# A change to a kernel

A Trainium2 kernel in Tile. Each change is traced through the code before it is run; then its result is given, and at the end why.

## The inputs

From the reference program:

~~~python
D_MODEL = 2048
BATCH = 1
SEQ = 256
DEPTH = 2
ATTN_WIDTH = D_MODEL // 2
DIFF_HEAD_DIM = 64
DIFF_HEADS = ATTN_WIDTH // (2 * DIFF_HEAD_DIM)
S5_WIDTH = D_MODEL // 2
S5_GROUP = 16
S5_GROUPS = S5_WIDTH // S5_GROUP
S5_STATE = 64
IN_WIDTH = 3 * ATTN_WIDTH + S5_WIDTH
MIX_WIDTH = ATTN_WIDTH + S5_WIDTH
Q_BLOCK = 128
RWKV_HEAD = 64
RWKV_HEADS = D_MODEL // RWKV_HEAD
DECAY_LORA = 96
AAA_LORA = 96
GATE_LORA = 256
D_FF = -(-8 * D_MODEL // (3 * 256)) * 256
N_EVEN = (DEPTH + 1) // 2
N_ODD = DEPTH // 2
RMS_EPS = 1e-6
GN_EPS = 64e-5
F32 = jnp.float32
kernel_name = "hybrid_diffattn_s5_rwkv7_sandwich"
~~~

The reference program's inputs, by name, type and shape:

~~~text
x: float32 [1, 256, 2048]
norm_gains: float32 [2, 4, 2048]
ev_w_in: float32 [1, 2048, 4096]
ev_lambda_qk: float32 [1, 4, 64]
ev_attn_subln: float32 [1, 128]
ev_s5_lambda_re: float32 [1, 64, 64]
ev_s5_lambda_im: float32 [1, 64, 64]
ev_s5_log_dt: float32 [1, 64]
ev_s5_b_re: float32 [1, 64, 64, 16]
ev_s5_b_im: float32 [1, 64, 64, 16]
ev_s5_c_re: float32 [1, 64, 16, 64]
ev_s5_c_im: float32 [1, 64, 16, 64]
ev_s5_d: float32 [1, 64, 16]
ev_s5_w_glu: float32 [1, 1024, 1024]
ev_w_out: float32 [1, 2048, 2048]
od_mu: float32 [1, 6, 2048]
od_w_r: float32 [1, 2048, 2048]
od_w_k: float32 [1, 2048, 2048]
od_w_v: float32 [1, 2048, 2048]
od_w0: float32 [1, 2048]
od_w1: float32 [1, 2048, 96]
od_w2: float32 [1, 96, 2048]
od_a0: float32 [1, 2048]
od_a1: float32 [1, 2048, 96]
od_a2: float32 [1, 96, 2048]
od_g1: float32 [1, 2048, 256]
od_g2: float32 [1, 256, 2048]
od_k_k: float32 [1, 2048]
od_k_a: float32 [1, 2048]
od_r_k: float32 [1, 32, 64]
od_ln_w: float32 [1, 2048]
od_ln_b: float32 [1, 2048]
od_w_o: float32 [1, 2048, 2048]
ffn_w_gate: float32 [2, 2048, 5632]
ffn_w_up: float32 [2, 2048, 5632]
ffn_w_down: float32 [2, 5632, 2048]
~~~

## The kernel

This version passes the check below. Parts that the changes do not touch are left out, as marked.

~~~python
import math
from contextlib import ExitStack, contextmanager
import numpy as np
import concourse.bass as bass
import concourse.tile as tile
from concourse import mybir
F32 = mybir.dt.float32
F32R = mybir.dt.float32r
BF16 = mybir.dt.bfloat16
I32 = mybir.dt.int32
AF = mybir.ActivationFunctionType
ALU = mybir.AluOpType
PSUM = bass.MemoryType.PSUM
DRAM = bass.MemoryType.DRAM
P = 128
T = 256
DM = 2048
KD = DM // P
DFF = 5632
KF = DFF // P
CB = 8
NBLK = 6208
GP = 4
NG = 16 // GP
C = 64
NC_ = T // C
LC = 32
HP = 1000
# ... lines 29 to 43 left out
XP = 20000
# ... lines 45 to 47 left out
NW = DM // 512
NF = DFF // 512
LO, LW, LD = 10, 14, 12
TR = 6
PINNED = (mybir.EngineType.Activation, mybir.EngineType.DVE, mybir.EngineType.Pool)
# ... lines 53 to 117 left out
    at, off = {}, 0
    for n, a in parts:
        at[n] = (off, a.shape[1])
# ... lines 121 to 161 left out
def _pack_weights(order, i):
    w = {n: np.asarray(f(i), np.float32) for n, f in WEIGHTS.items()}
    out = np.zeros((NBLK // CB, P, CB, P), np.float32)
    for b, (n, k, m) in enumerate(order):
        s = w[n][k * P:(k + 1) * P, m * P:(m + 1) * P]
        out[b // CB, :s.shape[0], b % CB, :s.shape[1]] = s
    return out.reshape(NBLK // CB, P, CB * P)
class Prog:
    def __init__(self, ctx, tc, d, layouts, dbg=None, stop=99):
        self.tc, self.nc, self.d, self.lay = tc, tc.nc, d, layouts
        self.dbg_fn, self.stop = dbg, stop
        self.n = 0
        self.strict, self.xw = False, []
# ... lines 175 to 181 stand in the diff
        self.sp = E(tc.tile_pool(name="sp", bufs=2))
        self.psg = E(tc.tile_pool(name="psg", bufs=3, space=PSUM))
        self.psa = E(tc.tile_pool(name="psa", bufs=2, space=PSUM))
        self.psb = E(tc.tile_pool(name="psb", bufs=3, space=PSUM))
        self.dp = E(tc.tile_pool(name="dp", bufs=1, space=DRAM))
        self.order = []
        self.wcur = None
        with self.tc.high_priority(offset=50000):
# ... lines 190 to 212 left out
    def slot(self, tag, bufs, dt=F32, shape=None, pool=None):
        return (pool or self.pp).tile(shape or [P, 8, T], dt, tag=tag, name=self.nm(tag), bufs=bufs)
    def arr(self, tag, bufs, n, dt=F32, pool=None):
# ... lines 216 to 228 left out
    def tmp(self, tag, shape=None, dt=F32):
        shape = shape or [P, T]
        n = math.prod(shape[1:])
        tag = self.alias.get(tag, tag)
        bufs, kb = self.TMP[tag]
        assert n <= kb * 256, (tag, shape)
        return (self.sp if tag in ("n", "ts") else self.pp).tile(shape, dt, tag=tag, name=self.nm(tag), bufs=bufs)
    def pg(self):
        return self.psg.tile([P, 512], F32, tag="pg", name=self.nm("pg"))
    def pa(self):
        return self.psa.tile([P, 512], F32, tag="pa", name=self.nm("pa"))
    def pb(self):
        return self.psb.tile([P, 512], F32, tag="pb", name=self.nm("pb"))
    def mm(self, out, lhsT, rhs, start=True, stop=True):
        self.pe(self.nc.tensor.matmul(out, lhsT, rhs, start=start, stop=stop))
    def warm(self, n):
        if n:
            w, ps = self.ident.bitcast(BF16), self.pa()
            for _ in range(n):
                self.pe(self.nc.tensor.matmul(ps[:, :T], w[:, :P], w, start=True, stop=True))
    def pe(self, ins):
# ... lines 250 to 277 stand in the diff
                return [self.slot(*t, F32R, [P, CB * P]) for _ in range(2)]
# ... lines 279 to 285 stand in the diff
            nc.sync.dma_start(r, self.d["wst"][c])
            if raw:
                return (r,)
            if home is not None:
                h, l = self.home(home)
# ... lines 291 to 298 stand in the diff
        self.order.append((w, k, m))
        nc = self.nc
        if b % CB == 0:
            c = b // CB
            self.wcur = self.ahead.pop(c, None) or self.chunk_load(c, raw, pool=pool, home=home)
        assert len(self.wcur) == (1 if raw else 2)
        s = slice((b % CB) * P, (b % CB) * P + P)
        return tuple(t[:, s] for t in self.wcur)
    def blocks(self, w, k, m, n=4, pool=False, home=None):
        o = len(self.order) % CB * P
        assert o + n * P <= CB * P
        for i in range(n):
            self.block(w, k, m + i, pool=pool, home=home)
        return tuple(t[:, o:o + n * P] for t in self.wcur)
    def mmb(self, ps, w, k, m, zh, zl, start, stop):
        o = ps[:, :T]
        if zl is None:
# ... lines 316 to 321 left out
    def n_outer(self, w, m, zH, zL=None, ks=None, ps=None, mid=None):
        self.lab(w + str(m // 4))
        ps = self.pg() if ps is None else ps
        ks = list(ks if ks is not None else range(len(zH)))
# ... lines 326 to 330 left out
    def tile(self, w, m, zH, zL, ks=None):
        self.lab(w + str(m // 4))
        ps = self.pg()
        ks = list(ks if ks is not None else range(len(zH)))
# ... lines 335 to 339 left out
    def k_steps(self, wm, zH, zL=None, tags="gggaabbb"):
        pss = [getattr(self, "p" + tags[a])() for a in range(len(wm))]
# ... lines 342 to 347 left out
    def k_outer(self, wm, zH, zL=None):
        for pss in self.k_steps(wm, zH, zL):
            pass
        return pss
    def hi(self):
        return self.tc.high_priority(offset=HP)
    def split(self, h, l, src, scale=None, lag=False):
        nc = self.nc
        if scale is None:
            nc.scalar.copy(h, src)
        else:
            nc.scalar.activation(h, src, AF.Copy, scale=scale)
        def rest():
            if scale is None:
                nc.vector.tensor_tensor(l, src, h.bitcast(F32), op=ALU.subtract)
            else:
                nc.vector.scalar_tensor_tensor(l, src, scale, h.bitcast(F32), op0=ALU.mult, op1=ALU.subtract)
        if lag:
            return rest
        rest()
    def rms_bc(self, acc, eps=1e-6, half=False, col=None, warm=(0, 0, 0)):
        nc = self.nc
        ps = self.pb()
# ... lines 371 to 384 left out
        for f in sorted({1.0, half}, reverse=True) if half else []:
            R = self.tmp("n")
# ... lines 387 to 397 left out
    def rms(self, ss, eps=1e-6):
        v = self.nc.vector
        s, ms, r = (self.tmp("ts", [P, 1]) for _ in range(3))
        v.tensor_reduce(s, ss, axis=mybir.AxisListType.X, op=ALU.add)
# ... lines 402 to 404 left out
    def rms_two(self, ss, msx, eps=1e-6):
        v, gp = self.nc.vector, self.nc.gpsimd
        s = self.tmp("ts", [P, 3])
        ms, r0, a, b, r1 = (self.tmp("ts", [P, 1]) for _ in range(5))
        v.tensor_reduce(s, ss, axis=mybir.AxisListType.X, op=ALU.add)
# ... lines 410 to 417 left out
    def gain(self, l, j, k):
        o = (l * 4 + j) * 16 + k
        return self.gains[:, o:o + 1]
# ... lines 421 to 423 left out
        def add(self, src, last=False):
            p, nc = self.p, self.p.nc
            sq = p.tmp("n")
            nc.scalar.activation(sq, src, AF.Square)
            if self.cur and not last:
                nc.gpsimd.tensor_tensor(self.cur[0], self.cur[0], sq, op=ALU.add)
            else:
                self.cur.append(sq)
    def halves(self, slots):
        return [t.rearrange("p a b -> p (a b)") for t in slots]
    def load_x(self, src):
        x = self.halves([self.xslots() for _ in range(2)])
        for t in range(2):
            self.nc.sync.dma_start(x[t], src[t])
        return x
    def gain_row(self, l, j, c, n=512, tag="gr"):
        t = self.tmp(tag, [P, n])
        o = (3 * l + j - 1) * DM + c
        self.nc.sync.dma_start(t, self.d["cr"][:, o:o + n])
        return t
# ... lines 444 to 448 left out
    def wide(self, w, n, zH, zL, ks, pss, nb=4, hook=None, first=True, last=True):
        ks = list(ks)
        o = [ps[:, :nb * P] for ps in pss]
        for a, k in enumerate(ks):
            self.lab(w)
            W = self.blocks(w, k, n, nb)
# ... lines 455 to 459 left out
    def skew(self, w, zH, zL, steps, late, homes=(), post=None):
        held, homes = [], list(homes)
        def piece(t, a, W):
            k, n, o, f, e = steps[a]
            self.lab(w)
            self.wmm(o[t], zH[k], zL[k], W, t, f, e)
            if e and post:
                post(t, n // 4, o[t])
        for a, (k, n, *_) in enumerate(steps):
            keep = a >= len(steps) - late
            home = homes.pop(0) if keep and homes and len(self.order) % CB == 0 else None
            self.lab(w)
            W = self.blocks(w, k, n, home=home)
            piece(0, a, W)
            yield 2
            if keep:
                held.append((a, W))
            else:
                piece(1, a, W)
                yield 2
# ... lines 480 to 493 stand in the diff
    def run(self, steps):
        for _ in steps:
            pass
    class Out:
        def __init__(self, p, m, l, j, n=NW, xs=None):
            self.p, self.m, self.l, self.j, self.xs, self.g = p, m, l, j, xs, {}
            self.ss = [p.sp.tile([P, 3, n], F32, tag=f"ss{t}", name=p.nm("ss"), bufs=1) for t in range(2)]
# ... lines 501 to 507 stand in the diff
                self.g[i] = p.gain_row(self.l, self.j, i * 512)
            g = self.g[i]
            ss, m = self.ss[t][:, :, i:i + 1], self.m[t][:, cs]
            junk = lambda: p.tmp("j", [P, 512])
            xt = None
            if self.xs is not None:
                xt = p.tmp("xt", [P, 512])
                nc.sync.dma_start(xt, self.xs[t][:, cs])
            with p.hi():
                if part is not None:
# ... lines 518 to 527 stand in the diff
    def flip(self, ps, src):
        for i in range(src.shape[1] // P):
            self.pe(self.nc.tensor.transpose(ps[:, i * P:(i + 1) * P], src[:, i * P:(i + 1) * P], self.ident))
    def half(self, tiles, k, n, t):
        return tiles[k // 8][:, k % 8:k % 8 + n, t * P:(t + 1) * P]
    def dram(self, shape):
        n = self.nm("dr")
        return self.dp.tile(shape, F32, tag=n, name=n)
    def evac_scaled(self, out, ps, R):
        with self.hi():
            self.nc.vector.tensor_tensor(out, ps, R, op=ALU.mult)
# ... lines 539 to 572 left out
    def sincos(self, x, n):
# ... lines 574 to 580 left out
        rest = 2 * math.pi - c1
# ... lines 582 to 591 left out
        ps, pc = self.sm(n), self.sm(n)
# ... lines 593 to 598 left out
        v.scalar_tensor_tensor(s, ps, 1.0, q, op0=ALU.add, op1=ALU.mult)
# ... lines 600 to 606 left out
        for _ in range(2):
            s2, c2_, ss = self.sm(n), self.sm(n), self.sm(n)
# ... lines 609 to 633 left out
        return self.tc.high_priority(offset=MID)
    def even(self):
        nc, v, gp = self.nc, self.nc.vector, self.nc.gpsimd
        with self.phase("ev"):
# ... lines 638 to 646 left out
            zH, zL = self.arr("Z", 4, 16, F32R), self.arr("Z", 4, 16, F32R)
# ... lines 648 to 653 left out
            _, R, R8 = self.rms_bc(acc.cur, half=0.125, col=r2)
# ... lines 655 to 668 left out
            def s5():
                S = [S0, self.s5_tables(cf, 1)]
# ... lines 671 to 681 left out
            def att():
                for h in range(8):
                    yield from until(lambda: len(st["qk"]) > h and st["vn"] > h // 4)
                    yield LA0
                    yield from self.attn(ce, lam, h, *st["qk"][h], st["v"][:, :, h % 4 * P:h % 4 * P + P], mH[h], mL[h], st)
                    st["att"] += 1
            def main():
                qk = {}
                for w, h in SEQ:
                    if w == "u":
                        ps = yield from self.tile("in", 24 + h, zH, zL)
                        self.evac_scaled(u[h], ps, R)
                        st["u"] += 1
                    elif w == "q":
                        q, k = self.tmp("q"), self.tmp("q")
                        ps = yield from self.tile("in", h, zH, zL)
                        self.evac_scaled(q, ps, R8)
                        ps = yield from self.tile("in", 8 + h, zH, zL)
                        self.evac_scaled(k, ps, R)
                        st["qk"].append((q, k))
                    else:
                        yield from self.values((zH, zL), 4 + h, None, "in", r2, lambda: until(lambda: st["pv"] >= 4 * h), st)
# ... lines 704 to 715 stand in the diff
                yield from first(12, 2)
                for m in range(8):
                    ps = yield from self.tile("glu", m, yH, yL)
                    with self.hi():
                        t, yg, o = self.tmp("t"), self.tmp("t"), self.tmp("t")
                        gp.tensor_tensor(yg, yH[m].bitcast(F32), yL[m].bitcast(F32), op=ALU.add)
                        nc.scalar.activation(t, ps, AF.Tanh, scale=0.5)
                        v.scalar_tensor_tensor(o, t, 1.0, yg, op0=ALU.add, op1=ALU.mult)
                        self.split(gH[m], gL[m], o, 0.5)
                yield from first(14, 2)
# ... lines 726 to 738 stand in the diff
            n = 0
            for d in main():
                n += d
                for side in sides:
                    while side[0] <= n:
                        side[0] = n + next(side[1], 1e9)
# ... lines 745 to 747 left out
    def s5_setup(self, ce):
# ... lines 749 to 751 left out
        keep = self.slot("k", 1, shape=[P, 7, n])
        lr, phi, mag, sn, cs, fr, fi = (keep[:, i] for i in range(7))
# ... lines 754 to 763 left out
        v.tensor_tensor(nre, mag, cs, op=ALU.mult)
# ... lines 765 to 778 left out
    def s5_tables(self, cf, qt):
        self.lab(f"s5t{qt}")
        nc, v, gp = self.nc, self.nc.vector, self.nc.gpsimd
        mag, sn, cs, fr, fi = cf
        NP = 8
        hs = slice(qt * NP, qt * NP + NP)
        S = self.slot("S", 2)
        flat = S.rearrange("p a b -> p (a b)")
        E = flat[:, 0:512].rearrange("p (j i s) -> p j i s", j=NP, i=2)
        M = flat[:, 512:1024].rearrange("p (j i s) -> p j i s", j=NP, i=2)
# ... lines 789 to 818 left out
        gp.tensor_tensor(g, gE, bc(mag, 2), op=ALU.mult)
        w = [self.tmp("s", [P, NP, LC]) for i in range(4)]
        gp.tensor_tensor(w[0], Ec, bc(fr, LC), op=ALU.mult)
        gp.tensor_tensor(w[1], Es, bc(fi, LC), op=ALU.mult)
        gp.tensor_tensor(w[2], Ec, bc(fi, LC), op=ALU.mult)
        gp.tensor_tensor(w[3], Es, bc(fr, LC), op=ALU.mult)
# ... lines 825 to 833 left out
    def s5_in(self, S, qt, u):
        self.lab(f"s5i{qt}")
        nc, v, gp = self.nc, self.nc.vector, self.nc.gpsimd
        NP, M = 8, S["M"]
        zsl = self.xslots if qt % 2 else self.mslots
        S["z"] = z = [zsl(shape=[P, 4, 2, NP, LC]) for _ in range(2)]
        for jj in range(NP):
# ... lines 841 to 851 left out
            for a in range(2):
                cs = slice(4 * a, 4 * a + 4)
# ... lines 854 to 856 left out
    def s5_scan(self, S, qt):
# ... lines 858 to 860 left out
        for c in range(8):
            zc = z[c // 4][:, c % 4]
            if c:
                last = z[(c - 1) // 4][:, (c - 1) % 4, :, :, LC - 1]
# ... lines 865 to 924 left out
    def attn(self, ce, lam, h, q, k, vt, oH, oL, st):
# ... lines 926 to 932 left out
        pss = [self.pa(), self.pa()]
# ... lines 934 to 938 left out
        for qt in range(2):
            nk = P * (qt + 1)
            sc = self.tmp("t2", [P, 2, T])
            mx, nm, ss, rs, r1 = (self.tmp("ts", [P, 2]) for _ in range(5))
# ... lines 943 to 967 left out
        st["pv"] += 1
        on = self.tmp("t")
        ms, mse, r2 = (self.tmp("ts", [P, 2]) for _ in range(3))
        for s in range(2):
            nc.scalar.activation(on[:, s * P:s * P + P], po[:, s * P:s * P + P], AF.Square, accum_out=ms[:, s:s + 1])
        v.tensor_scalar(mse, ms, 1.0 / 128, 1e-5, op0=ALU.mult, op1=ALU.add)
        nc.gpsimd.tensor_tensor(r2, mse, self.mhalf, op=ALU.pow)
        for s in range(2):
            nc.scalar.activation(on[:, s * P:s * P + P], po[:, s * P:s * P + P], AF.Copy, scale=r2[:, s:s + 1])
        yield LA3
        self.lab(f"att{h}")
        pt2 = self.pb()
        for s in range(2):
            self.pe(nc.tensor.transpose(pt2[:, s * P:s * P + P], on[:, s * P:s * P + P], self.ident))
        self.split(oH, oL, pt2[:, :T], sub8)
    def ffn(self, x, l, macc):
        nc, v, gp = self.nc, self.nc.vector, self.nc.gpsimd
# ... lines 985 to 994 stand in the diff
            sx = [self.sp.tile([P, NW], F32, tag=f"sx{t}", name=self.nm("sx"), bufs=1) for t in range(2)]
# ... lines 996 to 1012 stand in the diff
                    self.lab(gw)
# ... lines 1014 to 1031 stand in the diff
            some(0, 1)
            r0 = turn(1, 0, 4)
            add(1, 4, 4)
            r0()
            some(1, 0)
            r0 = turn(1, 4, 4)
            add(0, 8, 4)
            r0()
            self.fetch(4, base)
            some(1, 1)
            r0 = turn(0, 8, 4)
# ... lines 1043 to 1051 stand in the diff
            r0()
            r0 = turn(1, 12, 4)
            self.fetch(6, base)
            r0()
            self.fetch(7, base)
            for t in range(2):
                for q in range(NW):
                    nc.scalar.activation(self.tmp("j", [P, 512]), x[t][:, q * 512:(q + 1) * 512], AF.Square,
                                         accum_out=sx[t][:, q:q + 1])
            self.unpin()
            self.run(self.wide(gw, 0, zH, zL, range(12, KD), g, first=False))
            self.run(self.wide(uw, 0, zH, zL, range(KD), u))
            R, Rh, msx = [], [], []
            with self.hi():
                for t in range(2):
# ... lines 1067 to 1069 left out
                    R.append(r), Rh.append(h), msx.append(ms)
            xs = [self.dram([P, DM]) for _ in range(2)]
            for t in range(2):
                nc.sync.dma_start(xs[t][:], x[t])
            pH, pL, todo = [], [], []
# ... lines 1075 to 1086 left out
            def flips():
                while todo:
                    s, t, a = todo.pop(0)
                    self.lab("flips")
                    with self.hi():
                        ps = self.pa()
                        self.flip(ps, a)
                        ts = slice(t * P, t * P + P)
                        self.split(s[:, 0:4, ts], s[:, 4:8, ts], ps.rearrange("p (a b) -> p a b", b=P))
            pair(0, g, u)
            for i in range(1, NF):
                g, u = [self.pg(), self.pb()], [self.pg(), self.pb()]
                self.run(self.wide(gw, 4 * i, zH, zL, range(KD), g, hook=flips))
                self.run(self.wide(uw, 4 * i, zH, zL, range(KD), u, hook=flips))
# ... lines 1101 to 1103 left out
            out = Prog.Out(self, self.halves([self.mslots() for _ in range(2)]), l, 3, xs=None if l else xs)
            for n in range(NW - 1):
                o = [self.pg(), self.pb()]
# ... lines 1107 to 1113 stand in the diff
                if l:
                    self.R0.append(out.R(t))
                else:
# ... lines 1117 to 1124 stand in the diff
        w = self.tmp("n")[:, :2 * 6 * KD].rearrange("p (a i k) -> p a i k", a=2, k=KD)
        mu, mu1 = w[:, 0], w[:, 1]
        self.nc.sync.dma_start(mu, self.d["cm"].rearrange("p (i k) -> p i k", k=KD))
# ... lines 1128 to 1132 left out
    def rwkv(self, x, macc):
        nc, v, gp = self.nc, self.nc.vector, self.nc.gpsimd
        m, R0, R1 = macc.m, self.R0, self.R1
        self.rest = macc.rest
        with self.phase("od") as po:
            self.po = po
            with self.phase("odb"):
                xs = [self.dram([P, DM]) for _ in range(2)]
                co = {}
                vv = self.rwkv_keys(co, po, xs, x, m, R0, R1)
            with self.phase("odc"):
                self.alias = {"gr": "ft", "j": "T"}
                macc = self.rwkv_values(co, po, vv)
# ... lines 1146 to 1160 left out
        co.update(w0h=w0h, a0h=a0h, hka=hka, oka=oka, pc=pc)
# ... lines 1162 to 1174 left out
    def rwkv_keys(self, co, po, xs, x, m, R0, R1):
        nc, v, gp = self.nc, self.nc.vector, self.nc.gpsimd
# ... lines 1177 to 1189 left out
        def mix(j, HL, k):
            t = self.tmp("m")
            mix1(j, k, t)
            self.split(HL[0][k], HL[1][k], t)
        def mixes(j, tag="MA"):
# ... lines 1195 to 1198 left out
        mx = lambda: self.arr("MA", 4, 16, F32, po)
        rs = [[self.slot("MB", 4, F32R, pool=po) for _ in range(2)] for _ in range(2)]
        rr = tuple([s[k // 8][:, k % 8] for k in range(KD)] for s in rs)
        def norm(t, q, eng=None):
            cs = slice(q * 512, q * 512 + 512)
            xq, mq = x[t][:, cs], m[t][:, cs]
            with self.hi():
                v.scalar_tensor_tensor(xq, mq, R0[t], xq, op0=ALU.mult, op1=ALU.add)
                if eng:
                    eng.tensor_scalar(mq, xq, R1[t], None, op0=ALU.mult)
                else:
                    nc.scalar.activation(mq, xq, AF.Copy, scale=R1[t])
        def turn(t, q):
            self.lab("mix")
            with self.hi():
                ps = self.pb()
                self.flip(ps, m[t][:, q * 512:q * 512 + 512])
                k, b = 4 * q, t * P
                nc.scalar.copy(self.half(hs, k, 4, t), ps.rearrange("p (a b) -> p a b", b=P))
                w = self.slot("XI", 2, shape=[P, 2, 4, P], pool=po)
                t1, t2 = w[:, 0], w[:, 1]
                if t == 0:
                    gp.memset(t1[:, :, 0:1], 0.0)
                for i in range(4):
                    o, c = (t1[:, i], h[k + i][:, b - 1:b + P - 1]) if t else (t1[:, i, 1:], h[k + i][:, 0:P - 1])
                    nc.scalar.activation(o, c, AF.Copy, scale=mu[:, k + i:k + i + 1])
            return t, k, t1, t2
        def mix4(t, k, t1, t2):
            with self.hi():
# ... lines 1228 to 1230 left out
                return self.split(self.half(rs[0], k, 4, t), self.half(rs[1], k, 4, t), t2, lag=True)
        pss, W, base = [self.pg(), self.pg()], [], len(self.order) // CB
        def some(t, q):
            for k in range(4 * q, min(4 * q + 4, LW)):
                self.lab("wr")
                if t == 0:
# ... lines 1237 to 1248 stand in the diff
        l0()
        l0 = mix4(*w)
# ... lines 1251 to 1268 stand in the diff
        some(0, 3)
        w = turn(1, 1)
        l0()
        norm(1, 2)
        l0 = mix4(*w)
        some(1, 0)
        w = turn(1, 2)
        l0()
        norm(1, 3)
        l0 = mix4(*w)
        some(1, 1)
        w = turn(1, 3)
        l0()
        l0 = mix4(*w)
        self.fetch(7, base)
# ... lines 1284 to 1290 stand in the diff
                ps = self.pa()
                self.flip(ps, rt[t])
                d = self.tmp("ak", [P, 4, P])
                with self.hi():
                    nc.scalar.copy(d, ps.rearrange("p (a b) -> p a b", b=P))
                nc.sync.dma_start(r4[:, :, t * P:(t + 1) * P], d)
        self.run(self.wide("wr", 0, *rr, range(LW, KD), pss, first=False))
        rt = [self.tmp("ak", [P, 512]) for _ in range(2)]
        for t in range(2):
            with self.hi():
                nc.scalar.copy(rt[t], pss[t])
        self.strict = False
        for t in range(2):
            nc.sync.dma_start(xs[t][:], x[t])
        Rd = [r4[:, j] for j in range(4)] + [self.dram([P, T])[:] for _ in range(12)]
        def evac_r(j, ps):
            t = self.tmp("KR")
            with self.hi():
# ... lines 1309 to 1361 left out
        nc, v, gp = self.nc, self.nc.vector, self.nc.gpsimd
# ... lines 1363 to 1368 left out
        ps = self.pb()
# ... lines 1370 to 1381 left out
        nc.scalar.activation(iv, ld, AF.Exp, scale=-1.0)
# ... lines 1383 to 1386 left out
        nc.scalar.activation(kf, ta, AF.Identity, scale=col("hka"), bias=col("oka"))
# ... lines 1388 to 1393 left out
        ps = self.pb()
# ... lines 1395 to 1407 left out
        ps = self.n_outer("wk", j, *kk)
# ... lines 1409 to 1413 left out
        nc.scalar.activation(sq, k, AF.Square, scale=col("k_k"))
# ... lines 1415 to 1421 left out
        ps = self.pa()
# ... lines 1423 to 1438 left out
        ps = self.pa().rearrange("p (c h t) -> p c h t", c=NC_, h=2)
# ... lines 1440 to 1452 left out
        ps = self.pb()
# ... lines 1454 to 1476 left out
    def inverse2(self, co, po, hf, Td):
# ... lines 1478 to 1481 left out
        A, W = (self.slot("XI", 2, shape=[P, 2, 16, B], pool=po) for _ in range(2))
# ... lines 1483 to 1489 left out
        ps = self.pb()
# ... lines 1491 to 1497 left out
        ps = self.pb()
# ... lines 1499 to 1506 left out
    def values(self, vv, g, V, w="wv", col=None, wait=None, st=None):
        zH, zL = vv
        pss = [self.pg(), self.pg()]
        for k in range(KD):
            h, l = self.blocks(w, k, GP * g)
            for t in range(2):
                self.lab(f"{w}{g}")
                ts = slice(t * P, t * P + P)
                self.mm(pss[t], zH[k][:, ts], h, k == 0, False)
                self.mm(pss[t], zH[k][:, ts], l, False, False)
                self.mm(pss[t], zL[k][:, ts], h, False, k == KD - 1)
                yield 2
        if wait:
            yield from wait()
            st["v"] = V = self.slot("V", 1, shape=[P, 2, 512])
            st["vn"] += 1
        with self.hi():
            if col is not None:
                for t in range(2):
                    self.nc.scalar.activation(V[:, t], pss[t], AF.Copy, scale=col[:, t:t + 1])
            else:
                self.nc.scalar.copy(V[:, 0], pss[0])
                self.nc.vector.tensor_copy(V[:, 1], pss[1])
    def rwkv_values(self, co, po, vv):
        nc, v, gp = self.nc, self.nc.vector, self.nc.gpsimd
# ... lines 1532 to 1538 left out
        part = self.halves([self.xslots(), self.mslots()])
        V = [Vs[:, g % 2] for g in range(NG)]
# ... lines 1541 to 1560 left out
        late = []
        def end():
# ... lines 1563 to 1566 left out
        for s in range(NG * NC_):
# ... lines 1568 to 1576 left out
            while c == NC_ - 1 and g + 1 < NG and g + 1 not in have:
                fill(1)
            nxt = self.chunk(co, g, c, cur, nxt, fill, i2)
            if late and late[0][0] <= s - LAG:
                end()
            if c % 2:
                with self.mid():
                    late.append((s, self.finish(co, g, c // 2, Y, V[g], cur) + (oT[g],)))
            cur = nxt
        fill(FE)
        while late:
            end()
        fill(1000)
        out = Prog.Out(self, [self.halves([self.mslots()])[0], part[1]], 1, 1)
        self.run(self.wo(oT, NG - 1, part, out))
        self.strict = False
        return out
# ... lines 1594 to 1600 stand in the diff
                out.add(pss, n, part)
                continue
            with self.hi():
                for t in range(2):
                    if g == 0:
                        self.nc.scalar.copy(part[t][:, cs], pss[t])
                    else:
# ... lines 1608 to 1619 stand in the diff
        hf, NH, x0 = g // 2, 2 * GP, (g % 2) * 2 * GP
        hr = [slice(0, 64), slice(64, 128)]
        ix = lambda a: a.rearrange("p (x c) t -> p x c t", c=NC_)
        Tt = self.tmp("T", [C, NH, C])
        nc.sync.dma_start(Tt, ix(co["Tf"][hf])[:, x0:x0 + NH, c])
        CH = self.tmp("CH", [P, 2, GP, 2, C])
        nc.sync.dma_start(CH, co["CH"][g][:, c])
# ... lines 1627 to 1631 left out
        for h in range(2):
            nc.sync.dma_start(QB[hr[h], :, h], co["CH"][g][hr[h], c, 0, :, 1])
            nc.sync.dma_start(MV[hr[h], :, 0], ak[:, :, h])
            nc.scalar.copy(VB[hr[h], :, h], vs[:, :, h])
        ps = self.pa()
        for p in range(GP):
            self.mm(ps[:, p * P:(p + 1) * P], CH[:, 1, p].rearrange("p b t -> p (b t)"), QB[:, p].rearrange("p h t -> p (h t)"))
        MU = self.tmp("MU", [C, GP, 2, C])
        pv = ps.rearrange("p (j h t) -> p j h t", h=2, t=C)
# ... lines 1641 to 1662 left out
    def chunk(self, co, g, c, I, nxt, fill, i2):
# ... lines 1664 to 1666 left out
        S, CH, MU, uv, tk = co["S"], I["CH"], I["MU"], I["uv"], I["tk"]
        hd = lambda a: a.rearrange("p (x i) -> p x i", i=C)
        xs = [slice(x * C, x * C + C) for x in range(NH)]
        with self.mid():
# ... lines 1671 to 1678 left out
            gs = self.tmp("gs", [P, 512])
# ... lines 1680 to 1719 left out
        nc, v, gp = self.nc, self.nc.vector, self.nc.gpsimd
# ... lines 1721 to 1741 left out
    def finish2(self, co, g, t, Y, G, o):
        self.lab(f"fin{g}")
        nc, v = self.nc, self.nc.vector
        ps = self.pa()
# ... lines 1746 to 1748 left out
        ts = slice(t * P, t * P + P)
        zz = z.rearrange("p (j t) -> p j t", t=P)
        v.tensor_tensor(zz, ps.rearrange("p (j t) -> p j t", t=P), G, op=ALU.mult)
        self.split(o[:, 0:GP, ts], o[:, GP:2 * GP, ts], zz)
    def forward(self, out):
        macc = self.even()
        x = self.load_x([self.d["cx"][:, t * DM:(t + 1) * DM] for t in range(2)])
        x, macc = self.ffn(x, 0, macc)
        x, macc = self.rwkv(x, macc)
# ... lines 1758 to 1775 stand in the diff
    from concourse.bass_utils import run_bass_kernel_spmd
    inputs = {k: np.asarray(v) for k, v in inputs.items()}
    lays = {k: _layout(f, inputs) for k, f in CONST_SETS.items()}
# ... lines 1779 to 1784 left out
    d = {k: nc.dram_tensor(k, a.shape, F32, kind="ExternalInput").ap() for k, a in arrays.items()}
    d["wst"] = nc.dram_tensor("wst", (NBLK // CB, P, CB * P), F32, kind="ExternalInput").ap()
    out = nc.dram_tensor("out", (P, KD, T), F32, kind="ExternalOutput").ap()
    with tile.TileContext(nc, schedule_with_timeline_sim=True) as tc, ExitStack() as ctx:
        p = Prog(ctx, tc, d, {k: (l, a.shape[1]) for k, (a, l) in lays.items()})
        p.forward(out)
    assert len(p.order) == NBLK
    arrays["wst"] = _pack_weights(p.order, inputs)
# ... lines 1793 to 1795 left out
~~~

## The check

Each version is built for the chip and then run in the instruction-level simulator with its race detector on. The run must end, and the outputs must be finite and agree with the reference within bounds. A version can fail by a data race, a semaphore race, a deadlock, NaN or inf, wrong values, a read of memory that it has not written, or a refusal by the build. The simulator fills memory that was never written with NaN and refuses most reads of bytes that still belong to an earlier tile. Tile gives a tile its slot at its first write; tiles of one tag take their slots in the order in which the code first writes them, while other ready work may be reordered; a deadlock over slots is found when the kernel is built. The race detector takes semaphore waits and drains, with what follows from them, as order. Queue order serves between TensorE's matmuls and transposes, except in the row-tile case below; on another engine it does not order a compute instruction's write after an earlier compute instruction's read, whatever the distance. It also counts as data races, when nothing orders them, two engines on one PSUM bank and 32-partition quadrant, reads included; two matmuls from different row tiles of one tiling mode into one bank and quadrant; and two Pool instructions in which different Q7 cores both read or both write the same 16 partitions, the cores being counted from each operand's start partition. A wait on an engine's compute instruction covers its earlier compute instructions. Most reads of SBUF or PSUM bytes last written under another tensor's name are refused, padding included.

## Change 1, to the kernel above

~~~diff
--- before.py
+++ after.py
@@ -175,7 +175,7 @@
         self.ahead = {}
         self.alias = {}
         self.R0, self.R1 = [], []
-        self.mark, self.loose, self.gate = None, set(), {}
+        self.mark, self.gate = None, {}
         E = ctx.enter_context
         self.cp = E(tc.tile_pool(name="cp", bufs=1))
         self.wp = E(tc.tile_pool(name="wp", bufs=3))
@@ -250,28 +250,32 @@
         if self.strict:
             self.tc.keep_in_program_order(ins)
     def pin(self):
-        self.mark, self.loose, self.gate = self.nc.cur_bb.bb.instructions[-1], set(), {}
+        self.mark, self.late, self.spots, self.gate = self.nc.cur_bb.bb.instructions[-1], [], {}, {}
+    def due(self, n=0):
+        while len(self.late) > n:
+            self.spots.setdefault(self.nc.cur_bb.bb.instructions[-1].name, []).extend(self.late.pop(0))
     def unpin(self):
         traced = self.nc.cur_bb.bb.instructions
         start = next(k for k in reversed(range(len(traced))) if traced[k] is self.mark) + 1
+        moved = {i.name for a in self.spots.values() for i in a}
         last = {}
-        for i in traced[start:]:
-            if i.engine in PINNED and i.name not in self.loose:
-                if i.engine in last:
-                    self.after(i, last[i.engine])
-                last[i.engine] = i
+        for a in traced[start:]:
+            for i in ([] if a.name in moved else [a]) + self.spots.get(a.name, []):
+                if i.engine in PINNED:
+                    if i.engine in last:
+                        self.after(i, last[i.engine])
+                    last[i.engine] = i
+        assert not self.late
         self.mark, self.gate = None, last
     def after(self, i, j):
         self.tc.add_manual_dep(i, j.name, mybir.DependencyInfo(mybir.DependencyClass.NoSync, mybir.DependencyReason.DATA),
                                reason="order")
-    def gated(self, ins, loose=False):
+    def gated(self, ins):
         i = ins.ins
-        if loose:
-            self.loose.add(i.name)
-        elif self.mark is None and i.engine in self.gate:
+        if self.mark is None and i.engine in self.gate:
             self.after(i, self.gate[i.engine])
-    def fetch(self, i, base, home=None, loose=False):
-        self.ahead[base + i] = self.chunk_load(base + i, home=home, hp=XP if loose else HP, loose=loose)
+    def fetch(self, i, base, home=None):
+        self.ahead[base + i] = self.chunk_load(base + i, home=home)
     def home(self, t):
         if isinstance(t, tuple):
             if t[0] == "CH":
@@ -279,7 +283,7 @@
             t = self.slot(*t, F32R, pool=t[0] == "MA" and self.po or None)
         t = t.rearrange("p a b -> p (a b)")
         return [t[:, :CB * P], t[:, CB * P:]]
-    def chunk_load(self, c, raw=False, hp=None, pool=False, home=None, loose=False):
+    def chunk_load(self, c, raw=False, hp=None, pool=False, home=None):
         nc = self.nc
         with self.tc.high_priority(offset=HP if hp is None else hp):
             r = self.wp.tile([P, CB * P], F32, tag="wr", name=f"wr{c}")
@@ -291,8 +295,8 @@
             else:
                 h = self.wp.tile([P, CB * P], F32R, tag="wh", name=f"wh{c}")
                 l = self.wp.tile([P, CB * P], F32R, tag="wl", name=f"wl{c}")
-            self.gated(nc.scalar.copy(h, r), loose)
-            self.gated((nc.gpsimd if pool else nc.vector).tensor_tensor(l, r, h.bitcast(F32), op=ALU.subtract), loose)
+            self.gated(nc.scalar.copy(h, r))
+            self.gated((nc.gpsimd if pool else nc.vector).tensor_tensor(l, r, h.bitcast(F32), op=ALU.subtract))
             return (h, l)
     def block(self, w, k, m, raw=False, pool=False, home=None):
         b = len(self.order)
@@ -480,14 +484,15 @@
         for a, W in held:
             piece(1, a, W)
             yield 2
-    def seam(self, out, R, part=None):
+    def seam(self, out, R, part=None, x=None):
         def post(t, i, ps):
             if i == NW - 1 and t == 0:
                 self.pin()
-            n = len(self.nc.cur_bb.bb.instructions)
-            out.half(t, i, ps, part, i == NW - 1)
+            end = self.nc.cur_bb.bb.instructions[-1]
+            out.seam(t, i, ps, part and part(t, i), x)
             if t:
-                self.loose.update(a.name for a in self.nc.cur_bb.bb.instructions[n:])
+                traced = self.nc.cur_bb.bb.instructions
+                self.late.append(traced[next(k for k in reversed(range(len(traced))) if traced[k] is end) + 1:])
             elif i == NW - 1:
                 R(0)
         return post
@@ -501,7 +506,7 @@
         def add(self, pss, i, part=None):
             for t in range(2):
                 self.half(t, i, pss[t], part)
-        def half(self, t, i, ps, part=None, last=False):
+        def half(self, t, i, ps, part=None):
             p, nc, cs = self.p, self.p.nc, slice(i * 512, i * 512 + 512)
             v, gp = nc.vector, nc.gpsimd
             if i not in self.g:
@@ -518,10 +523,32 @@
                     v.tensor_tensor(m, ps, part[t][:, cs], op=ALU.add)
                     ps = m
                 nc.scalar.activation(junk(), ps, AF.Square, accum_out=ss[:, 0])
-                (gp if part is not None and not last else v).tensor_tensor(m, ps, g, op=ALU.mult)
+                (gp if part is not None else v).tensor_tensor(m, ps, g, op=ALU.mult)
                 if xt is not None:
                     v.scalar_tensor_tensor(xt, xt, 2.0, m, op0=ALU.mult, op1=ALU.mult, accum_out=ss[:, 1])
                     nc.scalar.activation(junk(), m, AF.Square, accum_out=ss[:, 2])
+        def ready(self, i):
+            with self.p.tc.high_priority(offset=XP):
+                self.g[i] = [self.p.gain_row(self.l, self.j, i * 512 + o, 256, "n") for o in (0, 256)]
+        def seam(self, t, i, ps, part=None, x=None):
+            p, nc, v, c = self.p, self.p.nc, self.p.nc.vector, i * 512
+            ss, m = self.ss[t][:, :, i:i + 1], self.m[t]
+            junk = lambda: p.pb()
+            with p.hi():
+                if part is not None:
+                    for o, a in part:
+                        v.tensor_tensor(m[:, c + o:c + o + a.shape[1]], ps[:, o:o + a.shape[1]], a, op=ALU.add)
+                    ps = m[:, c:c + 512]
+                if part is not None:
+                    nc.scalar.activation(junk(), ps, AF.Square, accum_out=ss[:, 0])
+                for o in (0, 256):
+                    v.tensor_tensor(m[:, c + o:c + o + 256], ps[:, o:o + 256], self.g[i][o // 256], op=ALU.mult)
+                if part is None:
+                    nc.scalar.activation(junk(), ps, AF.Square, accum_out=ss[:, 0])
+                if x is not None:
+                    v.scalar_tensor_tensor(junk(), x[t][:, c:c + 512], 2.0, m[:, c:c + 512], op0=ALU.mult, op1=ALU.mult,
+                                           accum_out=ss[:, 1])
+                    nc.scalar.activation(junk(), m[:, c:c + 512], AF.Square, accum_out=ss[:, 2])
         def R(self, t, msx=None):
             with self.p.hi():
                 return self.p.rms(self.ss[t][:, 0])[0] if msx is None else self.p.rms_two(self.ss[t], msx[t])
@@ -704,12 +731,17 @@
                 gH, gL = self.arr("Z", 4, 8, F32R), self.arr("Z", 4, 8, F32R)
                 part = self.halves([self.slot("Z", 4) for _ in range(2)])
                 yield from until(lambda: st["att"] >= OH)
+                tail = []
                 def first(n, nb=4):
                     pss = [self.pg(), self.pg()]
                     yield from self.wide("out", n, mH, mL, range(0, OH), pss, nb)
                     with self.hi():
                         for t in range(2):
-                            nc.scalar.copy(part[t][:, n * P:(n + nb) * P], pss[t][:, :nb * P])
+                            to = part[t][:, n * P:(n + nb) * P]
+                            if t and n >= 12:
+                                to = self.tmp("n")
+                                tail.append(to)
+                            nc.scalar.copy(to, pss[t][:, :nb * P])
                 for n in range(0, 12, 4):
                     yield from first(n)
                 yield from until(lambda: st["s5"] == 4)
@@ -726,13 +758,15 @@
                 yield from until(lambda: st["att"] == 8)
                 out = Prog.Out(self, self.halves([self.mslots() for _ in range(2)]), 0, 1)
                 ks = range(OH, 16)
+                out.ready(NW - 1)
                 for n in range(NW - 1):
                     pss = [self.pg(), self.pg()]
                     yield from self.wide("out", 4 * n, mH + gH, mL + gL, ks, pss)
                     out.add(pss, n, part)
+                rest = lambda t, i: [(0, tail[0]), (256, tail[1])] if t else [(0, part[0][:, 512 * i:512 * i + 512])]
                 pss = [self.pg(), self.pg()]
                 yield from self.skew("out", mH + gH, mL + gL, [(k, 4 * NW - 4, pss, k == OH, k == 15) for k in ks], LO,
-                                     [("S", 2), ("S", 2)], self.seam(out, lambda t: self.R0.append(out.R(t)), part))
+                                     [("S", 2), ("S", 2)], self.seam(out, lambda t: self.R0.append(out.R(t)), rest))
                 st["out"] = out
             sides = [[0, att()], [L0, s5()]]
             self.strict = STRICT
@@ -985,10 +1019,7 @@
         out, m, R0 = macc, macc.m, self.R0
         gw, uw, dw = f"gate{l}", f"up{l}", f"down{l}"
         with self.phase(f"ffn{l}"):
-            pa, gs = self.slot("PA", 4, F32R), []
-            for q in range(4):
-                with self.tc.high_priority(offset=XP):
-                    gs.append(self.gain_row(l, 2, q * 512, tag="e"))
+            pa, e = self.slot("PA", 4, F32R), self.tmp("e", [P, 512])
             sH, sL = ([self.slot("Z", 4, F32R) for _ in range(2)] for _ in range(2))
             zH, zL = ([s[k // 8][:, k % 8] for k in range(KD)] for s in (sH, sL))
             pb = self.slot("PB", 3, F32R)
@@ -996,17 +1027,18 @@
             self.strict = True
             def add(t, k, n):
                 cs = slice(k * P, (k + n) * P)
-                xp, xg = x[t][:, cs], m[t][:, cs]
                 with self.hi():
-                    v.scalar_tensor_tensor(xp, xg, R0[t], xp, op0=ALU.mult, op1=ALU.add)
-                    v.tensor_tensor(xg, xp, gs[k // 4][:, k % 4 * P:(k % 4 + n) * P], op=ALU.mult)
+                    v.scalar_tensor_tensor(x[t][:, cs], m[t][:, cs], R0[t], x[t][:, cs], op0=ALU.mult, op1=ALU.add)
             def turn(t, k, n):
                 self.lab("stage")
                 with self.hi():
-                    ps = self.pa()
-                    self.flip(ps, m[t][:, k * P:(k + n) * P])
-                    pv = ps[:, :n * P].rearrange("p (a b) -> p a b", b=P)
-                    return self.split(self.half(sH, k, n, t), self.half(sL, k, n, t), pv, lag=True)
+                    ps, z = self.pa(), self.tmp("e", [P, 512])
+                    self.flip(ps, x[t][:, k * P:(k + n) * P])
+                    for i in range(n):
+                        nc.scalar.activation(z[:, i * P:(i + 1) * P], ps[:, i * P:(i + 1) * P], AF.Copy,
+                                             scale=self.gain(l, 2, k + i))
+                    zv = z[:, :n * P].rearrange("p (a b) -> p a b", b=P)
+                    return self.split(self.half(sH, k, n, t), self.half(sL, k, n, t), zv, lag=True)
             g, u, W, base = [self.pg(), self.pb()], [self.pg(), self.pb()], [], len(self.order) // CB
             def some(t, q):
                 for k in range(4 * q, 4 * q + 4):
@@ -1014,18 +1046,21 @@
                     if t == 0:
                         W.append(self.blocks(gw, k, 0))
                     self.wmm(g[t], zH[k], zL[k], W[k], t, k == 0, False)
-            for i in range(2):
-                self.fetch(i, base, ("PC", 2), loose=True)
+            self.fetch(0, base, ("PC", 2))
             add(0, 0, 1)
             add(0, 1, 3)
             r0, r1 = turn(0, 0, 1), turn(0, 1, 3)
+            self.due(2)
             r0()
+            self.fetch(1, base, ("PC", 2))
             add(0, 4, 4)
             r1()
-            self.fetch(2, base)
+            self.due(1)
             some(0, 0)
             r0 = turn(0, 4, 4)
+            self.fetch(2, base)
             r0()
+            self.due()
             R0.append(out.R(1))
             self.fetch(3, base)
             add(1, 0, 4)
@@ -1043,9 +1078,9 @@
             add(1, 8, 4)
             r0()
             r0 = turn(1, 8, 4)
+            self.fetch(5, base)
             add(0, 12, 4)
             r0()
-            self.fetch(5, base)
             self.run(self.wide(gw, 0, zH, zL, range(8, 12), g, first=False, last=False))
             r0 = turn(0, 12, 4)
             add(1, 12, 4)
@@ -1107,7 +1142,9 @@
                 self.run(self.wide(dw, 4 * n, pH, pL, range(KF), o, hook=flips))
                 out.add(o, n)
             o = [self.pg(), self.pb()]
-            ks = [*range(20), *range(36, KF), *range(32, 36), *range(20, 32)]
+            ks = [*range(36, KF), *range(20), *range(32, 36), *range(20, 32)]
+            out.ready(NW - 1)
+            x = self.load_x([a[:] for a in xs])
             steps = [(k, 4 * NW - 4, o, k == ks[0], k == ks[-1]) for k in ks]
             self.R0, self.R1 = [], []
             def rest(t):
@@ -1117,8 +1154,7 @@
                     for a, b in zip((self.R0, self.R1), out.R(t, msx)):
                         a.append(b)
             out.rest = rest
-            self.run(self.skew(dw, pH, pL, steps, LD, [("Z", 4)] * (3 if l else 4), self.seam(out, rest)))
-            x = self.load_x([a[:] for a in xs])
+            self.run(self.skew(dw, pH, pL, steps, LD, [("Z", 4)] * (3 if l else 4), self.seam(out, rest, x=None if l else x)))
             return x, out
     def mix_consts(self):
         v = self.nc.vector
@@ -1237,12 +1273,11 @@
                     W.append(self.blocks("wr", k, 0))
                 self.wmm(pss[t], rr[0][k], rr[1][k], W[k], t, k == 0, False)
         self.strict = True
-        for i in range(4):
-            self.fetch(i, base, ("MA", 4), loose=True)
-        self.fetch(4, base, loose=True)
+        self.fetch(0, base, ("MA", 4))
         norm(0, 0, v)
         w = turn(0, 0)
         norm(0, 1)
+        self.fetch(1, base, ("MA", 4))
         l0 = mix4(*w)
         w = turn(0, 1)
         norm(0, 2)
@@ -1251,18 +1286,22 @@
         some(0, 0)
         w = turn(0, 2)
         l0()
+        self.fetch(2, base, ("MA", 4))
         l0 = mix4(*w)
+        self.due()
         norm(0, 3)
         some(0, 1)
         w = turn(0, 3)
         l0()
+        self.fetch(3, base, ("MA", 4))
         self.rest(1)
         l0 = mix4(*w)
-        self.fetch(5, base)
+        self.fetch(4, base)
         norm(1, 0, v)
         some(0, 2)
         w = turn(1, 0)
         l0()
+        self.fetch(5, base)
         norm(1, 1)
         l0 = mix4(*w)
         self.fetch(6, base)
@@ -1284,7 +1323,7 @@
         l0()
         some(1, 2)
         some(1, 3)
-        self.unpin()
+        self.late=[]; self.spots={}; self.mark=None
         r4 = self.dram([P, 4, T])
         def back():
             for t in range(2):
@@ -1594,7 +1633,7 @@
     def wo(self, oT, g, part, out=None):
         zH, zL = ({g * GP + p: oT[g][:, a + p] for p in range(GP)} for a in (0, GP))
         ks = range(g * GP, g * GP + GP)
-        for n in range(NW - 3 if out else NW):
+        for n in range(NW - 2 if out else NW):
             pss, cs = [self.pg(), self.pg()], slice(n * 512, n * 512 + 512)
             yield from self.wide("wo", 4 * n, zH, zL, ks, pss)
             if out:
@@ -1608,12 +1647,14 @@
                         self.nc.vector.tensor_tensor(part[t][:, cs], pss[t], part[t][:, cs], op=ALU.add)
         if out:
             steps = []
-            for n in range(NW - 3, NW):
+            for n in range(NW - 2, NW):
+                out.ready(n)
                 pss = [self.pg(), self.pb()]
                 steps += [(k, 4 * n, pss, k == ks[0], k == ks[-1]) for k in ks]
             self.R0 = []
-            yield from self.skew("wo", zH, zL, steps, len(steps), [("CH", 2), ("MA", 4), ("MA", 4)],
-                                 self.seam(out, lambda t: self.R0.append(out.R(t)), part))
+            yield from self.skew("wo", zH, zL, steps, len(steps), [("CH", 2)],
+                                 self.seam(out, lambda t: self.R0.append(out.R(t)),
+                                           lambda t, i: [(0, part[t][:, 512 * i:512 * i + 512])]))
     def chunk_in(self, co, g, c, Vs):
         self.lab(f"pre{g}")
         nc, v = self.nc, self.nc.vector
@@ -1758,18 +1799,23 @@
         x, macc = self.ffn(x, 1, macc)
         m, R = macc.m, self.R0
         nc, v = self.nc, self.nc.vector
-        def last(t, q):
+        def add(t, q):
             cs = slice(q * 512, q * 512 + 512)
             v.scalar_tensor_tensor(x[t][:, cs], m[t][:, cs], R[t], x[t][:, cs], op0=ALU.mult, op1=ALU.add)
-            ps = self.pa()
+        def turn(t, q):
+            cs, ps = slice(q * 512, q * 512 + 512), self.pa()
             self.flip(ps, x[t][:, cs])
             (nc.scalar.copy if q % 2 else v.tensor_copy)(m[t][:, cs], ps)
             nc.sync.dma_start(out[:, 4 * q:4 * q + 4, t * P:(t + 1) * P], m[t][:, cs].rearrange("p (a b) -> p a b", b=P))
-        for q in range(NW):
-            last(0, q)
-        macc.rest(1)
-        for q in range(NW):
-            last(1, q)
+        for t in range(2):
+            add(t, 0)
+            for q in range(NW):
+                if q < NW - 1:
+                    add(t, q + 1)
+                turn(t, q)
+            if t == 0:
+                self.due()
+                macc.rest(1)
         self.unpin()
 def kernel(**inputs):
     import concourse.bacc as bacc
~~~

### Trace

1. Hunks in order.
- `__init__`: `loose` goes; `late` and `spots` are first set in `pin`.
- `pin`/`due`/`unpin`/`gated`/`fetch`/`chunk_load`: `due` names an anchor after which queued instructions stand in the ACT, DVE and Pool chain; `unpin` builds that chain.
- `seam`: queues each t=1 seam in `late`.
- `Out.half`, `ready`, `Out.seam`: gains in tag `n`, junk outputs in PSUM tag `pb`.
- `even`: `tail` tiles of tag `n`, `ready(3)`, callable `part`.
- `ffn`: the gain moves into `turn`, tile tag `e`; `due(2)`, `due(1)`, `due()`; fetches move.
- Down projection: order of `ks`, `load_x` earlier, `x` to the seam.
- `rwkv_keys`: fetches move, `due()` is added, `unpin()` becomes three assignments.
- `wo`: skew over two column blocks, one home instead of three.
- `forward`: `add`/`turn` split, `due()` before `rest(1)`.

2. Are `late` and `spots` set before use? `post(0, 3)` calls `pin`. In `even` and the down projection the skew covers only i=3, and within a step t=0 precedes t=1. In `wo`, `late` is `len(steps)` = 8, so every t=0 piece runs first: `post(0,2)`, `post(0,3)` with `pin`, then `post(1,2)`, `post(1,3)`. Every append follows a `pin`. Closed.

3. Lengths of `late`. `even`: one entry; in ffn 0 only the last `due()` pops. `wo`: two entries; in ffn 1 `due(2)` pops none, `due(1)` pops the seam of (1,2), `due()` that of (1,3). Down projections: one each, popped in `rwkv_keys` or `forward`. The assert on `late` holds.

4. Legality of the junk. `junk = lambda: p.pb()` is [P,512] fp32, one bank. ACT and DVE may write fp32 to PSUM as the Trainium skill's PSUM page states. The `scalar_tensor_tensor` takes x and m from SBUF, so no DVE instruction takes two PSUM inputs. Closed.

5. Does the junk disturb tag order in `pb`, which has three buffers? Tiles of a tag are first written in the order the code writes them. Take `even` first: both `pss` are `pg`, so the seam's `pb` tiles are junk of (0,3) and (1,3). In ffn 0 `turn` uses `pa`, and `u[1]` in `pb` is written by the `up` pass after `unpin()`. No `pb` tile that the pinned stretch needs follows the moved junk. Closed.

6. Down projection of ffn 0: `o = [pg, pb]`. There are 44 steps and the last 12 are kept, so `o[1]` is written at step 0, ahead of any junk. With x there are three junk tiles per half. In `rwkv_keys`, `turn` also takes `ps = self.pb()`, and in code it follows the (1,3) junk. A chain placing that junk at `due()`, after the ACT copies of `turn(0,0)`, would oppose tag order. Is the chain built? `self.late=[]; self.spots={}; self.mark=None` replaces `unpin`, so no manual edges are added. The (1,3) junk is free to run before the flips. Its data exist by then: matmuls into `o[1]`, gains and x precede. This conflict closes on the removed chain. `gate` stays `{}` from `pin`, so later `gated` calls add nothing.

7. `wo` with `out`: g = 3, `ks` has four entries, n = 2 and 3, eight steps. For each n, `pss = [self.pg(), self.pb()]`. Call the `pb` tiles A (n=2, t=1) and B (n=3, t=1). First writes to `pb` in code order:
- `post(0,2)`: junk j02, by ACT Square.
- `post(0,3)`: j03, after `pin`.
- held steps 0 to 3, t=1: matmuls into A.
- `post(1,2)`: j12.
- held steps 4 to 7, t=1: matmuls into B.
- `post(1,3)`: j13.
With three slots: j02 slot 0, j03 slot 1, A slot 2, j12 and B the next two, then j13. B comes after j12 in tag order.

8. Where does j12 stand in the ACT chain? `self.late.append(...)` puts all of seam (1,2) in the first entry. In ffn 1:
`add(0, 0, 1)`, `add(0, 1, 3)`, `r0, r1 = turn(0, 0, 1), turn(0, 1, 3)`, `self.due(2)`, `r0()`, `self.fetch(1, ...)`, `add(0, 4, 4)`, `r1()`, `self.due(1)`.
The pop happens at `due(1)`; the anchor is the last instruction of `r1()`. `unpin` in ffn 1 is still called, and it skips moved names at their traced places and emits them after the anchor. So `self.after(i, last[i.engine])` makes j12's Square follow, on ACT, the `nc.scalar.activation(z..., ps...)` of `turn(0,0,1)` and `turn(0,1,3)`.

9. What do those ACT instructions need? They read `ps = self.pa()`, written by `self.flip(ps, x[t]...)`, TensorE transposes through `self.pe`. With `strict` true `pe` calls `keep_in_program_order`. ffn sets `self.strict = True` before `add` and `turn`; `rwkv_values` resets `self.strict = False` only after `self.run(self.wo(...))`, so `wo` was strict (the line setting it is left out). The flips are traced after B's matmuls, hence follow them on TensorE.

10. The loop: B's first matmul waits for j12's first write (tag order); j12 waits for the ACT copies of `turn(0,0,1)` (manual edge); those wait for the flips; the flips wait for B's matmuls (TensorE order). Could another slot free B? No: the wait is for B's turn in the tag, so three free slots do not help. Could j12 lie outside the chain? It is on `Activation`, in `PINNED`, and traced after the mark set by `post(0,3)`. Could it be moved behind only fetches? The two `turn` calls precede `due(1)`. Nothing breaks the loop.

11. Remaining places. `wo` holds 4 x 8 = 32 blocks, four chunks: one in `CH`, three in the three `wh`/`wl` buffers, as before with six and three homes. `forward` uses `pa` in `turn`, and its moved junk is followed by no `pb` tile. The pool depth of tag `n` for `ready(2)` and `ready(3)` (four tiles) is left out. Values: scaling after the flip by `self.gain(l, 2, k + i)` multiplies the same per-column gain, now per partition; the sum over the `ks` order is unaffected.

12. Weighing: the loop of step 10 lies in the build's slot allocation, before anything runs, and every schedule meets it, provided that strict TensorE order spans `wo` and ffn 1. Forecast: a deadlock found at build, between tag `pb` in the last `wo` blocks and the moved seam of ffn 1.

Verdict before the run: it deadlocks (chance of passing: 13 in 100).

### Result

The version deadlocked.

~~~text
DeadlockException: Deadlock detected!
Tile n2048_22141 (needed by I-22142, InstDMACopy from kernel.py::446) is waiting for a slot of tag 'n' of pool 'sp' (bufs=5); all of that tag's slots are held by n1837_17131, n1838_17133, n1841_17137, n1842_17139, n995_8667.
Tile wh373_10569 (needed by I-10571, InstTensorCopy from kernel.py::298) is waiting for a slot of tag 'wh' of pool 'wp' (bufs=3); all of that tag's slots are held by wh371_10482, wh372_10531, wh373_10545.
Tile wr376_10728 (needed by I-10729, InstDMACopy from kernel.py::290) is waiting for a slot of tag 'wr' of pool 'wp' (bufs=3); all of that tag's slots are held by wr373_10567, wr374_10580, wr375_10671.
Tile H1262_12460 (needed by I-12480, InstMemset from kernel.py::1422) is waiting for a slot of tag 'H' of pool 'odb' (bufs=4); all of that tag's slots are held by H1053_10378, H1054_10379, H1196_11926, H1229_12193.
Tile M1155_11236 (needed by I-11237, InstMemset from kernel.py::1208) is waiting for a slot of tag 'M' of pool 'sp' (bufs=2); all of that tag's slots are held by M1142_11217, M997_8672.
Tile MA1114_10937 (needed by I-10969, InstMemset from kernel.py::1219) is waiting for a slot of tag 'MA' of pool 'od' (bufs=4); all of that tag's slots are held by MA1061_10388, MA1064_10409, MA1069_10464, MA1113_10936.
If the tiles on a line above must be live at the same time, raise bufs= for their tag or give some of them another tag.
  line 1834, in kernel: with tile.TileContext(nc, schedule_with_timeline_sim=True) as tc, ExitStack() as ctx:
~~~

## Trying a fix

The "wh" line decides. At 832 even and 2112 ffn blocks, "rwkv_keys" starts at chunk 368. "some(0, 1)" reads chunks 370 and 371, "some(0, 2)" 372 and 373. The change fetches 371 and 373 after those calls, so "block" loads wh371_10482 and wh373_10545 itself; "fetch(5, base)" then loads 373 again as wh373_10569. The three holders await the t=1 reads, which follow "some(0, 3)", which needs 374, queued behind the duplicate. The "n" line names wo's four gains (n1837 to n1842), whose readers lie behind this.

A repair must fetch each chunk before its first "some"; extra buffers would keep the duplicates. The ffn fetches already do. Step 10's loop is separate and unreached: "skew" must write both held outputs before the late junk.

~~~diff
--- before.py
+++ after.py
@@ -463,5 +463,5 @@
                 hook()
     def skew(self, w, zH, zL, steps, late, homes=(), post=None):
-        held, homes = [], list(homes)
+        held, homes, ends = [], list(homes), []
         def piece(t, a, W):
             k, n, o, f, e = steps[a]
@@ -469,5 +469,7 @@
             self.wmm(o[t], zH[k], zL[k], W, t, f, e)
             if e and post:
-                post(t, n // 4, o[t])
+                ends.append((t, n // 4, o[t]))
+                if t == 0:
+                    post(*ends.pop())
         for a, (k, n, *_) in enumerate(steps):
             keep = a >= len(steps) - late
@@ -485,4 +487,6 @@
             piece(1, a, W)
             yield 2
+        for end in ends:
+            post(*end)
     def seam(self, out, R, part=None, x=None):
         def post(t, i, ps):
@@ -1291,16 +1295,16 @@
         self.due()
         norm(0, 3)
+        self.fetch(3, base, ("MA", 4))
         some(0, 1)
         w = turn(0, 3)
         l0()
-        self.fetch(3, base, ("MA", 4))
         self.rest(1)
         l0 = mix4(*w)
         self.fetch(4, base)
         norm(1, 0, v)
+        self.fetch(5, base)
         some(0, 2)
         w = turn(1, 0)
         l0()
-        self.fetch(5, base)
         norm(1, 1)
         l0 = mix4(*w)
~~~

Each chunk is now loaded once: 368 to 371 fill four MA slots, 372 to 374 three wh slots, and 375 waits only for "some(1, 2)". In wo the pb order becomes j02, j03, A, B, j12, j13, so B no longer waits for the moved Square; A, B and one junk tile fit three slots. The risk is ffn 1 and the last pinned stretch, never reached by the failed build, and left-out uses of "n". Passing is somewhat likelier than not. Chance of passing: 64 in 100.

The patched version passed the check.

The run confirms that fetching chunks 371 and 373 before their first `some` removes this deadlock; it was not run on a chip. The patch cures the fault and keeps the change's other parts, except that both fetches start earlier in the code and that seam (1, 2) of `wo` is traced after the last held matmuls. The try's "A repair must fetch each chunk before its first `some`" asks more than this loop needs: by the code, the earlier fetch of 371 alone would open it, since the unread second tile of 373 gives its slot back once it is written, and the earlier fetch of 373 alone would not. Neither move was run alone. The reordered `post` calls in `skew` were not tested alone, and their need rests partly on the left-out line that sets `strict`. `fetch` still accepts a chunk already read.

## Why change 1 failed

The rule follows from `block` and the slot order: a fetch serves only if it is traced before the block that opens its chunk; later, `block` has already loaded the chunk without the fetch's home, and the fetch makes a second tile that nothing reads. Here chunk 371 took a `wh` slot in place of an `MA` slot and holds it until `some(1, 1)`. With 372 and 373 it fills the tag, so 374, which `some(0, 3)` needs ahead of those reads, would find no slot even without the second tile of 373. Before the change, fetches 0 to 4 stood ahead of the first `norm` and fetch 5 before `some(0, 2)`. The build then finds the closed loop over slots.

On a chip. The build stops while the instructions are being ordered, so no program exists and nothing reaches a chip.

The trace in hindsight. Right outcome, wrong cause. Steps 7 to 10 decided the forecast with a cycle over tag `pb` between `wo` and ffn 1; the message names no `pb` tile, and its stuck `wh` and `wr` loads belong to `rwkv_keys`, which comes earlier. The failed build did not reach that cycle, and the patched version reorders the `post` calls in `skew`, so no run decides whether it would have closed.

Step 12's "between tag `pb` in the last `wo` blocks and the moved seam of ffn 1" is false of this stop: it is tag `wh`. Step 5's "No `pb` tile that the pinned stretch needs follows the moved junk" is false: `g[1]` is a `pb` tile, first written in `some(1, 0)`; harmless, as that follows `due()`. Step 1 noted "fetches move", yet no step counted them against `some`. Step 9 rested partly on a left-out line.

To carry over. When a change moves prefetches, count for each one which block call first needs its chunk: a prefetch placed after that call loads the chunk twice, and the first load takes the slots that the block call names, here the default `wh` and `wl`, even where the fetch names a home.
